# A change to a kernel

A Trainium2 kernel in raw Bass. Each change is traced through the code before it is run; then its result is given, and at the end why.

## The inputs

From the reference program:

~~~python
D_MODEL = 2048
BATCH = 1
SEQ = 256
DEPTH = 1
HEAD_DIM = 128
N_SB_HEADS = 8
N_DSA_HEADS = 8
N_IDX_HEADS = 16
IDX_DIM = 64
ROPE_THETA = 500000.0
ROPE_DIM = HEAD_DIM // 4
IDX_ROPE_DIM = IDX_DIM // 4
MAX_TOPK = 256
D_FF = 5632
CONV_WIDTH = 3
Q_BLOCK = 128
EPS = 1e-6
SB_W = N_SB_HEADS * HEAD_DIM
DSA_W = N_DSA_HEADS * HEAD_DIM
IDX_QW = N_IDX_HEADS * IDX_DIM
IN_SPLITS = (SB_W, SB_W, SB_W, DSA_W, DSA_W, DSA_W, IDX_QW, IDX_DIM, N_IDX_HEADS, D_MODEL, D_MODEL)
IN_COLS = sum(IN_SPLITS)
IN_OFFSETS = tuple(int(v) for v in np.cumsum(IN_SPLITS)[:-1])
kernel_name = "hybrid_stickbreak_dsa_convffn"
_drawn_inputs = setup_inputs
def setup_inputs(seed: int = 0) -> dict:
    key = jax.random.key(seed)
    ks = jax.random.split(key, 13)
    f32 = jnp.float32
    x = jax.random.normal(ks[0], (BATCH, SEQ, D_MODEL), f32)
    positions = jnp.broadcast_to(jnp.arange(SEQ, dtype=jnp.int32), (BATCH, SEQ))
    attn_norm_g = 1.0 + 0.02 * jax.random.normal(ks[1], (D_MODEL,), f32)
    w_in = jax.random.normal(ks[2], (D_MODEL, IN_COLS), f32) * D_MODEL ** -0.5
    q_norm_g = 1.0 + 0.02 * jax.random.normal(ks[3], (HEAD_DIM,), f32)
    k_norm_g = 1.0 + 0.02 * jax.random.normal(ks[4], (HEAD_DIM,), f32)
    w_branch = jax.random.normal(ks[5], (SB_W + DSA_W, D_MODEL), f32) * SB_W ** -0.5
    w_out = jax.random.normal(ks[6], (D_MODEL, D_MODEL), f32) * D_MODEL ** -0.5
    ffn_norm_g = 1.0 + 0.02 * jax.random.normal(ks[7], (D_MODEL,), f32)
    w_up = jax.random.normal(ks[8], (D_MODEL, 2 * D_FF), f32) * D_MODEL ** -0.5
    conv_w = jax.random.normal(ks[9], (CONV_WIDTH, 2 * D_FF), f32) * CONV_WIDTH ** -0.5
    conv_b = 0.01 * jax.random.normal(ks[10], (2 * D_FF,), f32)
    w_down = jax.random.normal(ks[11], (D_FF, D_MODEL), f32) * D_FF ** -0.5
    return {"x": x, "positions": positions, "attn_norm_g": attn_norm_g, "w_in": w_in,
            "q_norm_g": q_norm_g, "k_norm_g": k_norm_g, "w_branch": w_branch, "w_out": w_out,
            "ffn_norm_g": ffn_norm_g, "w_up": w_up, "conv_w": conv_w, "conv_b": conv_b,
            "w_down": w_down}
def setup_inputs(seed=0):
    import zlib
    import numpy as np
    out = dict(_drawn_inputs(seed))
    spreads = {}
    factors = {'attn_norm_g': 3.152, 'q_norm_g': 8.0, 'k_norm_g': 8.0, 'ffn_norm_g': 3.947, 'conv_b': 8.0}
    for name, (base, spread) in spreads.items():
        noise = np.random.default_rng([zlib.crc32(name.encode()), seed]).standard_normal(out[name].shape)
        drawn = base * np.exp(spread * noise) if base else spread * noise
        out[name] = __import__('jax').numpy.asarray(drawn.astype(out[name].dtype))
    for name, factor in factors.items():
        out[name] = (out[name] * factor).astype(out[name].dtype)
    return out
~~~

## The kernel

This version passes the check below. Parts that the changes do not touch are left out, as marked.

~~~python
import math
from collections import namedtuple
import numpy as np
import concourse.bass as bass
from concourse import mybir
from contextlib import ExitStack
def hybrid_layer(nc, x, positions, attn_norm_g, w_in, q_norm_g, k_norm_g, w_branch, w_out,
                 ffn_norm_g, w_up, conv_w, conv_b, w_down, out):
    f32 = mybir.dt.float32
    f32r = mybir.dt.float32r
    i32 = mybir.dt.int32
    ACT = mybir.ActivationFunctionType
# ... lines 13 to 15 left out
    P = 128
    S, D = x.shape[1], x.shape[2]
    TH = S // P
    KT = D // P
# ... lines 20 to 22 left out
    FF = w_down.shape[0]
    FT = FF // P
# ... lines 25 to 30 left out
    GRP = 512
    CK = 2
    CPG = KT // CK
    BLOCK = 2 * GRP
# ... lines 35 to 39 left out
    TAIL_CK = 4
# ... lines 41 to 43 left out
    C_HEADS = C_ROWS + NB * 2 * CPG
    C_GATES = C_HEADS + 4 * CPG
    C_BRANCH = C_GATES + 8 * CPG
    C_OUT = C_BRANCH + 4 * CPG
    C_UP = C_OUT + 4 * CPG
# ... lines 49 to 66 stand in the diff
            chunk += 2 if made is None else 4
        assert all(sorted(s.pair for s in table if s.m == m) == [*range(PAIRS)] for m in range(2))
        return table, chunk
    STEPS, C_END = down_steps()
    S_LIST = [s for s in STEPS if s.made is not None]
    S_COUNT = {s: i for i, s in enumerate(S_LIST)}
    S_LAST = [[s for s in S_LIST if s.m == m][-1] for m in range(2)]
    P_END = [STEPS[PAIRS].chunk, C_END]
# ... lines 75 to 80 left out
    for first in (C_ROWS, C_HEADS, C_GATES, C_BRANCH, C_OUT, C_UP, C_DOWN):
        assert first % SLOTS == 0
# ... lines 83 to 89 left out
    with ctx:
        KB = 1024
# ... lines 92 to 94 left out
        def at(name, shape, offset, dtype=f32):
            assert offset + 4 * int(np.prod(shape)) <= ARENA
            return nc.alloc_sbuf_tensor_at(name, [P, *shape], dtype, offset=base + offset)
        def sem(name):
            return ctx.enter_context(nc.semaphore(name))
# ... lines 100 to 105 left out
        ffT = at("ffT", [FT, 2 * S], 0, f32r)
# ... lines 107 to 109 left out
        raw = [at(f"raw{i}", [2 * GRP], (136 + 4 * i) * KB) for i in range(SLOTS)]
        hi = [at(f"hi{i}", [2 * GRP], (152 + 4 * i) * KB, f32r) for i in range(SLOTS)]
        lo = [at(f"lo{i}", [2 * GRP], (168 + 4 * i) * KB, f32r) for i in range(SLOTS)]
        ident = at("ident", [P], 184 * KB)
        params = at("params", [2 * KT + 4 * 2 * FT], 184 * KB + 512)
# ... lines 115 to 180 left out
        junk2 = at("junk2", [TH, GRP], 40 * KB)
        U0 = A0
        u = [[at(f"u{b}{i}", [S + 2], U0 + (4 * b + i) * 1056) for i in range(4)]
             for b in range(2)]
        conv = [[at(f"conv{b}{i}", [S], U0 + 9 * KB + (2 * b + i) * KB) for i in range(2)]
                for b in range(2)]
# ... lines 187 to 200 stand in the diff
        w_used = sem("w_used")
        x_in = [sem(f"x_in{i}") for i in range(2 * TH)]
        pos_in = sem("pos_in")
        small_in = sem("small_in")
# ... lines 205 to 321 left out
        ffT_done = sem("ffT_done")
        down_full = sem("down_full")
        sum13_done = sem("sum13_done")
        sum2_done = sem("sum2_done")
        sum4_done = sem("sum4_done")
# ... lines 327 to 333 stand in the diff
        y_summed = sem("y_summed")
        stored = sem("stored")
        passed = sem("passed")
        block = ctx.enter_context(nc.Block())
# ... lines 338 to 343 left out
        def wait_full(engine, full, group, count, bank, end):
            if bank < count - 1:
                engine.wait_ge(full, (count - 1) * group + bank + 1)
            else:
                engine.wait_ge(w_used, end)
        @block.sync
        def _(sp):
            def load(slot, dst, src):
                sp.dma_start(dst, src).then_inc(w_landed[slot], 16)
            def load_group(c0, w, step, col, n=CPG, width=GRP, per=CK):
# ... lines 354 to 367 left out
            with sp.Fori(0, NB) as b:
                for g in range(2):
                    load_group(C_ROWS + g * CPG, w_in, 2 * CPG * b,
                               2 * BLOCK + (NB - 1) * BLOCK + g * GRP - BLOCK * b)
            with sp.Fori(0, 4) as g:
                load_group(C_HEADS, w_in, CPG * g, GRP * g)
            with sp.Fori(0, 8) as g:
                load_group(C_GATES, w_in, CPG * g, GATE_AT + GRP * g)
            with sp.Fori(0, 4) as g:
                load_group(C_BRANCH, w_branch, CPG * g, GRP * g)
            with sp.Fori(0, 4) as g:
                load_group(C_OUT, w_out, CPG * g, GRP * g)
            with sp.Fori(0, NU) as n:
                for b in range(2):
                    load_group(C_UP + b * CPG, w_up, 2 * CPG * n, b * FF + GRP * n)
            for i, step in enumerate(STEPS):
                for k in range(2):
                    if i < 2:
                        wait_alone(sp, lo_done, step.raw + k - AHEAD)
                    else:
                        old = STEPS[i - 2]
                        wait_alone(sp, lo_done, old.chunk + k + 1)
                        if old.made is not None:
                            wait_alone(sp, (sum13_done, sum4_done)[k], S_COUNT[old] + 1)
                    kt = 2 * step.pair + k
                    load((step.raw + k) % SLOTS, raw[(step.raw + k) % SLOTS][:, :],
                         w_down[kt * P:(kt + 1) * P, step.m * BLOCK:(step.m + 1) * BLOCK])
# ... lines 395 to 405 left out
        def _(act):
            def split(c0, step=0, slots=1, width=2 * GRP):
                s = c0 % SLOTS
                act.wait_ge(w_landed[s], 16 * (c0 // SLOTS + 1) + 16 * slots * step)
                if c0 >= SLOTS:
                    act.wait_ge(w_used, c0 - SLOTS + 1 + SLOTS * slots * step)
# ... lines 412 to 416 left out
            def rms_copy(k):
                act.wait_ge(rms_full, k + 1)
                act.activation(rms_row[:, :], B[0][:, 0:S], ACT.Copy).then_inc(rms_done, 1)
            def transposed_hi(dst, gain, k, kts):
                for kt in kts:
                    act.wait_ge(xT_full, k * KT + kt + 1)
                    act.activation(dst[:, kt, 0:S], B[kt % 4][:, 0:S], ACT.Copy,
                                   scale=params[:, gain + kt:gain + kt + 1]).then_inc(xT_hi, 1)
# ... lines 425 to 454 left out
            act.activation(params[:, KT:2 * KT + 8 * FT], A[3][:, KT:2 * KT + 8 * FT],
                           ACT.Copy).then_inc(params_done, 1)
            act.wait_ge(w_used, C_ROWS)
            act.activation(tailT[0:TAIL, :], A[2][0:TAIL, S:2 * S], ACT.Copy)\
                .then_inc(tailT_half, 1)
            def rows_body(b, index):
                for g in range(2):
                    for j in range(CPG):
# ... lines 463 to 487 left out
                        if g == 0 and j == 5:
                            act.wait_ge(iqT_full, 1 + b)
                            act.activation(iqT[:, :, :].rearrange("p a s -> p (a s)"),
                                           B[0][:, :], ACT.Copy).then_inc(iqT_hi, 1)
# ... lines 492 to 511 left out
            def column_halves(full, done, bank, dst, group, end, tiles=range(4)):
                for ct in tiles:
                    wait_full(act, full, group, 4, ct, end)
                    act.activation(dst[ct][:, :], bank[ct][:, S:2 * S], ACT.Copy).then_inc(done, 1)
            def heads_body(qk, half):
# ... lines 517 to 528 left out
                for r in range(2):
                    act.wait_ge(qn_T, 2 * i + r + 1)
                    act.activation(qkT[:, ds(NH + 2 * i, 2), r * S:(r + 1) * S],
                                   B[r][:, :].rearrange("p (h s) -> p h s", h=2),
                                   ACT.Copy).then_inc(qkT_done, 1)
# ... lines 534 to 537 left out
            def gates_body(h):
# ... lines 539 to 564 left out
                for full, done, bank, at_head in ((sb_full, sb_hi, B[2], h),
                                                  (ds_full, ds_hi, B[3], NH + h)):
                    act.wait_ge(full, 1 + h + 1)
                    act.activation(oT[:, ds(at_head, 1), 0:S], bank[:, 0:S].unsqueeze(1),
                                   ACT.Copy).then_inc(done, 1)
            with act.Fori(0, NH) as h:
                gates_body(h)
            def merged_hi(n, ct):
                act.wait_ge(mix_done, 4 * n + ct + 1)
                act.activation(mT[:, ds(4 * n + ct, 1), 0:S], br[0][ct][:, :].unsqueeze(1),
                               ACT.Copy).then_inc(mT_hi, 1)
# ... lines 576 to 599 left out
            def out_body(m, first):
                for g in range(2):
                    for j in range(CPG):
# ... lines 603 to 607 left out
                        if not first and g == 0 and j == 0:
                            act.activation(warm[:, :], warm[:, :], ACT.Sqrt).then_inc(passed, 1)
                    for t in range(TH):
                        act.wait_ge(row_done, 4 * m + 2 * g + t + 1)
                        act.wait_ge(ss_done, 2 * TH + 4 * m + 2 * g + t - 1)
                        act.activation(junk2[:, t, :],
                                       y[:, t, ds(GRP * 2 * m + GRP * g, GRP)], ACT.Square,
# ... lines 615 to 617 left out
            def gate_half(n, ct):
                wait_full(act, col_full, 16 + n, 4, ct, C_UP + CPG + 2 * CPG * n)
                act.activation(u[0][ct][:, 2:S + 2], A[ct][:, S:2 * S], ACT.Copy)\
                    .then_inc(part_done, 1)
            def val_half(n, ct):
                wait_full(act, bcol_full, 4 + n, 4, ct, C_UP + 2 * CPG + 2 * CPG * n)
                act.activation(u[1][ct][:, 2:S + 2], B[ct][:, S:2 * S], ACT.Copy)\
                    .then_inc(bpart_done, 1)
            def gate_silu(n, ct):
                e = 4 * n + ct
                act.wait_ge(gate_w0, e + 1)
                act.activation(silu[ct][:, :], conv[0][ct % 2][:, :], ACT.Silu,
                               bias=params[:, ds(2 * KT + 3 * 2 * FT + e, 1)])\
                    .then_inc(silu_done, 1)
            def ff_hi(n, ct):
                e = 4 * n + ct
                act.wait_ge(act_done, e + 1)
                act.activation(ffT[:, ds(e, 1), 0:S], conv[1][ct % 2][:, :].unsqueeze(1),
                               ACT.Copy).then_inc(ffT_hi, 1)
# ... lines 637 to 664 left out
            def down_hi(c, src, width=2 * GRP):
                act.wait_ge(w_used, c - SLOTS + 1)
                act.activation(hi[c % SLOTS][:, 0:width], src[:, 0:width], ACT.Copy)\
                    .then_inc(hi_done, 1)
                up_step(NU, c - C_DOWN - AHEAD)
# ... lines 670 to 684 stand in the diff
                        down_hi(step.chunk + k, weights_in(step.raw + k))
            def down_summed(step):
                down_hi(step.chunk, weights_in(step.raw), GRP)
                down_hi(step.chunk + 1, weights_in(step.raw + 1))
                act.wait_ge(sum13_done, S_COUNT[step] + 1)
                down_hi(step.chunk + 2, sum13)
                act.wait_ge(sum2_done, S_COUNT[step] + 1)
                act.wait_ge(sum4_done, S_COUNT[step] + 1)
                down_hi(step.chunk + 3, sum24)
            def copy_p1(m):
# ... lines 695 to 709 stand in the diff
            def split(c0, step=0, slots=1, width=2 * GRP):
                s = c0 % SLOTS
                dve.wait_ge(hi_done, c0 + 1 + SLOTS * slots * step)
                dve.tensor_tensor(lo[s][:, 0:width], raw[s][:, 0:width],
                                  hi[s][:, 0:width].bitcast(f32), ALU.subtract)\
                    .then_inc(lo_done, 1)
            def mean_squares(k, parts):
                dve.wait_ge(ss_done, 2 * TH + 4 * TH * k)
                dve.tensor_reduce(var2[:, :], ss[:, :, 0:parts], AX.X, ALU.add)\
                    .then_inc(var_done, 1)
                dve.wait_ge(var_done, 2 * k + 1)
                dve.tensor_scalar(var2[:, :], var2[:, :], 1.0 / D, EPS, ALU.mult, ALU.add)\
# ... lines 722 to 729 left out
            def transposed_lo(dst, gain, k, kts):
                for kt in kts:
                    dve.wait_ge(xT_hi, k * KT + kt + 1)
                    dve.scalar_tensor_tensor(
                        dst[:, kt, S:2 * S], B[kt % 4][:, 0:S],
                        params[:, gain + kt:gain + kt + 1], dst[:, kt, 0:S].bitcast(f32),
                        ALU.mult, ALU.subtract).then_inc(xT_lo, 1)
# ... lines 737 to 742 left out
            def angles():
# ... lines 744 to 750 left out
                for q in range(2):
                    then(dve.tensor_scalar(turn[:, q, :, :], ang[:, q, :, :], 1.0 / (2 * math.pi),
                                           0.25 * q, ALU.mult, ALU.add))
                then(dve.tensor_scalar(turn[:, :, :, :], turn[:, :, :, :], ROUND, None, ALU.add))
                then(dve.tensor_scalar(turn[:, :, :, :], turn[:, :, :, :], -ROUND, None, ALU.add))
                def flat(t):
                    return t[:, :, :, :].rearrange("p a b c -> p (a b c)")
                for piece in (TWO_PI_A, TWO_PI_B, TWO_PI_C):
                    then(dve.scalar_tensor_tensor(flat(ang), flat(turn), -piece, flat(ang),
                                                  ALU.mult, ALU.add))
                then(dve.tensor_scalar(ang[:, 1, :, :], ang[:, 1, :, :], math.pi / 2, None,
                                       ALU.add))
# ... lines 763 to 789 left out
            def rows_body(b, index):
                for g in range(2):
                    for j in range(CPG):
# ... lines 793 to 813 left out
                        if index and g == 0 and j == 5:
                            dve.wait_ge(iqT_hi, b)
                            dve.tensor_tensor(iqT_lo[:, :, :].rearrange("p a s -> p (a s)"),
                                              B[0][:, :], iqT[:, :, :].bitcast(f32)
                                              .rearrange("p a s -> p (a s)"),
                                              ALU.subtract).then_inc(iqT_done, 1)
                        if index and g == 1 and j in (2, 6):
                            pair = j // 4
                            for h in range(2):
                                for t, k0, k1 in halves:
# ... lines 824 to 826 left out
                                    dve.scalar_tensor_tensor(
                                        scores[:, k0:k1], relu[pair][:, h, k0:k1],
                                        wix[:, t, ds(4 * (b - 1) + k, 1)], scores[:, k0:k1],
                                        ALU.mult, ALU.add).then_inc(score_add, 1)
# ... lines 831 to 835 left out
            def column_sums(ready, done, bank, halves_, count, dst, tiles=range(4)):
                for ct in tiles:
                    dve.wait_ge(ready, count + ct + 1)
                    dve.tensor_tensor(dst(ct), bank[ct][:, 0:S].unsqueeze(1),
                                      halves_[ct][:, :].unsqueeze(1), ALU.add).then_inc(done, 1)
# ... lines 841 to 853 left out
            def heads_body(qk, half):
                i = 2 * qk + half
                for j in range(CPG):
                    split(C_HEADS + AHEAD + j, i, CPG // SLOTS)
                    if j == 1:
                        dve.wait_ge(sq_done, i + 1)
                        dve.tensor_reduce(ms[:, :], sq[:, :, :, :].rearrange(
                            "p r h d -> p (r h) d"), AX.X, ALU.add).then_inc(ms_done, 1)
# ... lines 862 to 888 left out
            def gates_body(h):
                for j in range(CPG):
# ... lines 891 to 903 left out
                    if j == 2:
                        dve.wait_ge(ln_done, h + 1)
                        dve.scalar_tensor_tensor(stay[:, :], B[0][:, 0:KEYS], 0.0, soft[:, :],
                                                 ALU.max, ALU.add).then_inc(stay_raw, 1)
# ... lines 908 to 965 left out
            def u_sum(b, n, ct):
                ready, full_at, done = ((part_done, 64, col_done), (bpart_done, 16, bcol_done))[b]
                dve.wait_ge(ready, full_at + 4 * n + ct + 1)
                dve.tensor_tensor(u[b][ct][:, 2:S + 2], (A, B)[b][ct][:, 0:S],
                                  u[b][ct][:, 2:S + 2], ALU.add).then_inc(done, 1)
            def neighbours(b, n, ct):
                e = 4 * n + ct
                w2, w1, w0 = ((gate_w2, gate_w1, gate_w0), (val_w2, val_w1, val_w0))[b]
                for k, before, done in ((1, w2, w1), (0, w1, w0)):
                    column = 2 * KT + 2 * FT * k + b * FT
                    dve.wait_ge(before, e + 1)
                    dve.scalar_tensor_tensor(conv[b][ct % 2][:, :], u[b][ct][:, k:k + S],
                                             params[:, ds(column + e, 1)], conv[b][ct % 2][:, :],
                                             ALU.mult, ALU.add).then_inc(done, 1)
            def ff_lo(n, ct):
                e = 4 * n + ct
                dve.wait_ge(ffT_hi, e + 1)
                dve.tensor_tensor(ffT[:, ds(e, 1), S:2 * S], conv[1][ct % 2][:, :].unsqueeze(1),
                                  ffT[:, ds(e, 1), 0:S].bitcast(f32), ALU.subtract)\
                    .then_inc(ffT_done, 1)
# ... lines 986 to 1013 left out
            def down_lo(c, src, width=2 * GRP):
                s = c % SLOTS
                dve.wait_ge(hi_done, c + 1)
                dve.tensor_tensor(lo[s][:, 0:width], src[:, 0:width],
                                  hi[s][:, 0:width].bitcast(f32), ALU.subtract)\
                    .then_inc(lo_done, 1)
                up_step(NU, c - C_DOWN - AHEAD)
            def weights(r):
                return raw[r % SLOTS]
            def sums13(step):
                for r in (step.raw, step.raw + 1):
                    dve.wait_ge(w_landed[r % SLOTS], 16 * (r // SLOTS + 1))
                if S_COUNT[step]:
                    dve.wait_ge(lo_done, S_LIST[S_COUNT[step] - 1].chunk + 3)
                b1, b2 = weights(step.raw), weights(step.raw + 1)
                dve.tensor_tensor(sum13[:, 0:GRP], b1[:, 0:GRP], b1[:, GRP:2 * GRP], ALU.add)
                dve.tensor_tensor(sum13[:, GRP:2 * GRP], b1[:, GRP:2 * GRP], b2[:, GRP:2 * GRP],
                                  ALU.add).then_inc(sum13_done, 1)
            def sums24(step):
                n, b2 = S_COUNT[step] + 1, weights(step.raw + 1)
# ... lines 1034 to 1053 stand in the diff
                cols = quarter(m, t, h)
# ... lines 1055 to 1071 stand in the diff
                add_to(m, 0, 1, u2_sum[:, :], ALU.subtract)
                dve.wait_ge(y_summed, summed(m, "21q4" if m == 0 else "u3"))
                add_to(m, 1, 0, u3_sum[:, :])
                dve.wait_ge(y_summed, summed(m, "22e8" if m == 0 else "22v5"))
                add_to(m, 1, 1, u3_sum[:, :], ALU.subtract)
            def add_direct(m):
                before = ("11p1", "12v5", None, "22v5") if m == 0 else \
                    ("11p1", "12u2", "21u3", "22u3")
                for t in range(TH):
                    for h in range(2):
                        o = 2 * t + h
# ... lines 1083 to 1119 stand in the diff
            add_direct(1)
        @block.gpsimd
        def _(pool):
            pool.memset(rows_in[:, :, :], 0.0).then_inc(rows_zero, 1)
# ... lines 1124 to 1137 left out
            pool.dma_start(rows_in[0:2 * FT, 2:5, :], conv_w.rearrange("k (t p) -> t k p", p=P))\
                .then_inc(conv_in, 16)
            pool.dma_start(rows_in[0:2 * FT, 5, :], conv_b.rearrange("(t p) -> t p", p=P))\
# ... lines 1141 to 1145 left out
            for i, f in enumerate(FREQS):
# ... lines 1147 to 1152 left out
            def rotate(dst, src, rot, cos, sin, heads, half, sem_mid, count, sem_end):
# ... lines 1154 to 1162 left out
                pool.tensor_tensor(dst, rot[:, 0], rot[:, 1], ALU.add).then_inc(sem_end, 1)
# ... lines 1164 to 1244 left out
            def mix_body(n, last):
# ... lines 1246 to 1254 left out
                for ct in range(4):
# ... lines 1256 to 1261 left out
                    pool.tensor_tensor(br[0][ct][:, :], br[0][ct][:, :], br[1][ct][:, :],
                                       ALU.add).then_inc(mix_done, 1)
# ... lines 1264 to 1266 left out
            def column(first, e):
                return params[:, ds(first + e, 1)].to_broadcast([P, S])
            CONV_B = 2 * KT + 3 * 2 * FT
            def begin(b, n, ct, ready, at_, done):
                e = 4 * n + ct
                if not isinstance(e, int) or e >= 2:
                    pool.wait_ge((silu_done, ffT_done)[b], e - 1)
                pool.wait_ge(ready, at_ + e + 1)
# ... lines 1275 to 1277 left out
                pool.tensor_tensor(conv[b][ct % 2][:, :], u[b][ct][:, 2:S + 2],
                                   column(2 * KT + 2 * FT * 2 + b * FT, e), ALU.mult)\
# ... lines 1280 to 1283 left out
            def val_tiles(n):
                for ct in range(4):
# ... lines 1286 to 1289 left out
                    pool.tensor_tensor(c, c, column(CONV_B + FT, e), ALU.add)\
# ... lines 1291 to 1295 left out
            gate_tiles(0)
            val_tiles(0)
            gate_tiles(1)
            with pool.Fori(2, NU) as n:
# ... lines 1300 to 1329 stand in the diff
                return pe.matmul(o, l, r, start=start, stop=stop, skip_group_check=True)
            def rows_chunk(c, slot, src, kts, width, outs, first, last, free, full):
                n = len(kts)
                wh = hi[slot][:, 0:n * width].rearrange("p (k c) -> p k c", k=n)
                wl = lo[slot][:, 0:n * width].rearrange("p (k c) -> p k c", k=n)
                pe.wait_ge(lo_done, c)
                for o, (bank, t, c0, c1) in enumerate(outs):
                    if first and free is not None:
                        free(o)
                    out_ = bank[:, 0:c1 - c0]
                    for j, kt in enumerate(kts):
                        xh = src[:, kt, t * P:(t + 1) * P]
                        xl = src[:, kt, S + t * P:S + (t + 1) * P]
                        mm(out_, xh, wh[:, j, c0:c1], first and j == 0, False)
# ... lines 1344 to 1347 left out
                i.then_inc(w_used, 1)
            def cols_chunk(c, slot, src, kts, bank, first, last, free, full):
# ... lines 1350 to 1352 left out
                for ct in range(4):
                    if first and free is not None:
                        free(ct)
                    cs = slice(ct * P, (ct + 1) * P)
                    for j, kt in enumerate(kts):
                        if not (first and j == 0):
                            mm(bank[ct][:, 0:S], wl[:, j, cs], src[:, kt, 0:S], False, False)
                        i = mm(bank[ct][:, :], wh[:, j, cs], src[:, kt, :], first and j == 0,
                               last and j == CK - 1)
                        if first and j == 0:
                            mm(bank[ct][:, 0:S], wl[:, j, cs], src[:, kt, 0:S], False, False)
                    if last and ct < 3:
                        i.then_inc(full, 1)
                i.then_inc(w_used, 1)
            def transposes(k, kts, src):
                for kt in kts:
                    if kt >= 4:
                        pe.wait_ge(xT_lo, k * KT + kt - 3)
                    for t in range(TH):
                        i = pe.transpose(B[kt % 4][:, t * P:(t + 1) * P],
                                         src[:, t, kt * P:(kt + 1) * P], ident[:, :])
# ... lines 1374 to 1382 left out
            def keep_warm(count):
                for _ in range(count):
                    pe.transpose(A[0][:, 0:P], ident[:, :], ident[:, :])
# ... lines 1386 to 1388 left out
            pe.transpose(A[3][:, 0:KT], rows_in[0:KT, 0, :], ident[0:KT, 0:KT])\
# ... lines 1390 to 1393 left out
            for c in range(C_ROWS):
# ... lines 1395 to 1403 left out
                for j in range(TAIL_CK):
                    kt = TAIL_CK * c + j
                    mm(A[2][0:TAIL, :], wh[:, j, :], hT[:, kt, :], kt == 0, False)
                    i = mm(A[2][0:TAIL, 0:S], wl[:, j, :], hT[:, kt, 0:S], False, kt == KT - 1)
                i.then_inc(w_used, 1)
# ... lines 1409 to 1411 left out
            for k in range(4):
                at_ = 2 * KT + 2 * FT * k
# ... lines 1414 to 1554 left out
            for m in range(2):
                for g in range(2):
# ... lines 1557 to 1561 left out
                    for j in range(CPG):
                        if m == 0 and g == 0:
                            pe.wait_ge(mT_done, CK * (j + 1))
                        rows_chunk(C_OUT + CPG * (2 * m + g) + j + 1, j % SLOTS, mT,
                                   range(CK * j, CK * (j + 1)), GRP,
                                   [(A[2 * g + t], t, 0, GRP) for t in range(TH)], j == 0,
# ... lines 1568 to 1572 left out
            def up_body(n):
# ... lines 1574 to 1584 left out
                for b in range(2):
                    for j in range(CPG):
                        if first_pair and b == 0:
                            pe.wait_ge(xT_lo, KT + CK * (j + 1))
                        cols_chunk(C_UP + b * CPG + 2 * CPG * n + j + 1, j % SLOTS, h2T,
                                   range(CK * j, CK * (j + 1)), (A, B)[b], j == 0,
# ... lines 1591 to 1601 left out
            def down_product(m, bank, c, half, xh, xl, last=False):
                o = banks.index(bank)
                first = (m, o) not in touched
                touched.add((m, o))
                if first and m == 0:
                    if o < 4:
                        pe.wait_ge(col_done, 64 + 4 * NU)
                    else:
                        pe.wait_ge(bcol_done, 16 + 4 * NU)
                elif first:
                    pe.wait_ge(y_summed, summed(0, ("11p2", "12v3", "21q4", "22e8", "11p1",
                                                    "22v5", "u2", "u3")[o]))
                    if o == 4:
                        pe.wait_ge(p1_copied, 1)
                cols = slice(half * GRP, (half + 1) * GRP)
                wh, wl = hi[c % SLOTS][:, cols], lo[c % SLOTS][:, cols]
                mm(bank[:, :], xh, wh, first, False)
                mm(bank[:, :], xl, wh, False, False)
                return mm(bank[:, :], xh, wl, False, last)
            def ff_part(kt, t):
                return ffT[:, kt, t * P:(t + 1) * P], ffT[:, kt, S + t * P:S + (t + 1) * P]
            def down_plain(step, last):
                for k in range(2):
                    c, kt = step.chunk + k, 2 * step.pair + k
                    end = last and k == 1
                    pe.wait_ge(lo_done, c + 1)
                    if step.m == 0:
# ... lines 1629 to 1653 stand in the diff
                else:
                    down_summed(step)
_INS = ["x", "positions", "attn_norm_g", "w_in", "q_norm_g", "k_norm_g", "w_branch", "w_out",
        "ffn_norm_g", "w_up", "conv_w", "conv_b", "w_down"]
# ... lines 1658 to 1672 left out
~~~

## The check

Each version is built for the chip and then run in the instruction-level simulator with its race detector on. The run must end, and the outputs must be finite and agree with the reference within bounds. A version can fail by a data race, a semaphore race, a deadlock, NaN or inf, wrong values, a read of memory that it has not written, or a refusal by the build. The simulator fills memory that was never written with NaN and refuses most reads of bytes that still belong to an earlier tile. The race detector takes semaphore waits and drains, with what follows from them, as order. Queue order serves between TensorE's matmuls and transposes, except in the row-tile case below; on another engine it does not order a compute instruction's write after an earlier compute instruction's read, whatever the distance. It also counts as data races, when nothing orders them, two engines on one PSUM bank and 32-partition quadrant, reads included; two matmuls from different row tiles of one tiling mode into one bank and quadrant; and two Pool instructions in which different Q7 cores both read or both write the same 16 partitions, the cores being counted from each operand's start partition. A wait on an engine's compute instruction covers its earlier compute instructions. Most reads of SBUF or PSUM bytes last written under another tensor's name are refused, padding included.

## Change 1, to the kernel above

~~~diff
--- before.py
+++ after.py
@@ -49,18 +49,20 @@
     NU = FF // GRP
     C_DOWN = C_UP + NU * 2 * CPG
     PAIRS = FT // 2
-    EARLY = 6
-    SUMMED = [*range(EARLY, EARLY + 8), 0, 1, 2]
+    BATCHES = [(6, 2, 3), (8, 2, 7), (10, 2, 11), (12, 1, 15), (0, 2, 26), (2, 1, 30)]
+    SUMMED = [k + j for k, n, _ in BATCHES for j in range(n)]
     Step = namedtuple("Step", "m pair made chunk raw")
     def down_steps():
-        first = [(0, k, None) for k in range(EARLY)]
-        rest = [k for k in range(EARLY, PAIRS) if k not in SUMMED]
-        for i, k in enumerate(rest):
-            first += [(0, SUMMED[i], i), (0, k, None)]
+        first = [(0, k, None) for k in range(6)]
+        rest = [k for k in range(13, PAIRS)]
+        for i in range(7):
+            first += [(0, SUMMED[i], i), (0, rest[i], None)]
+        first += [(0, k, None) for k in rest[7:]]
         rest = [k for k in range(PAIRS) if k not in SUMMED]
-        second = []
-        for i, k in enumerate(rest):
-            second += [(1, SUMMED[i], i), (1, k, None)]
+        second = [(1, rest[0], None)]
+        for i in range(10):
+            second += [(1, SUMMED[i], i), (1, rest[i + 1], None)]
+        second += [(1, rest[11], None)]
         table, chunk = [], C_DOWN
         for i, (m, pair, made) in enumerate(first + second):
             table.append(Step(m, pair, made, chunk, C_DOWN + 2 * i))
@@ -187,14 +189,21 @@
         silu = [at(f"silu{i}", [S], U0 + (13 + i) * KB) for i in range(4)]
         sum13 = at("sum13", [2 * GRP], 104 * KB)
         sum24 = at("sum24", [2 * GRP], 108 * KB)
-        left_at = {k: (112 + 3 * (k - EARLY) if k >= EARLY else 186 + 3 * k) * KB for k in SUMMED}
-        left = {k: at(f"left{k}", [3, 2, P], left_at[k], f32r) for k in SUMMED}
-        whole = {k: at(f"whole{k}", [2, S], left_at[k]) for k in SUMMED}
-        left_raw = [at("left_raw0", [4, P], 204 * KB), at("left_raw1", [4, P], 196 * KB)]
-        u2_sum = at("u2_sum", [GRP], 198 * KB)
-        u3_sum = at("u3_sum", [GRP], 200 * KB)
+        left_at = [(112 + 3 * i if i < 7 else 186 + 3 * (i - 7)) * KB for i in range(len(SUMMED))]
+        FIRST_OF = [sum(n for _, n, _ in BATCHES[:b]) for b in range(len(BATCHES))]
+        leftb = [at(f"leftb{b}", [n, 3, 2, P], left_at[FIRST_OF[b]], f32r)
+                 for b, (_, n, _) in enumerate(BATCHES)]
+        whole = [at(f"whole{b}", [n, 2, S], left_at[FIRST_OF[b]])
+                 for b, (_, n, _) in enumerate(BATCHES)]
+        left_raw = [at(f"left_raw{b}", [n, 4, P], (108 if b == 0 else 196) * KB)
+                    for b, (_, n, _) in enumerate(BATCHES)]
+        u2_sum = at("u2_sum", [GRP], 200 * KB)
+        u3_sum = at("u3_sum", [GRP], 202 * KB)
+        def ff_pairs(k, n):
+            return ffT[:, 2 * k:2 * (k + n), :].rearrange("p (b k) (q s) -> p b k q s", b=n, q=2)
         banks = [ctx.enter_context(nc.psum_tensor(f"bank{i}", [P, 512], f32)) for i in range(8)]
         A, B = banks[:4], banks[4:]
+        DIRECT, PARTIAL = (A, B), (B, A)
         w_landed = [sem(f"w_landed{i}") for i in range(SLOTS)]
         hi_done = sem("hi_done")
         lo_done = sem("lo_done")
@@ -327,7 +336,8 @@
         whole_done = sem("whole_done")
         left1_raw = sem("left1_raw")
         left2_raw = sem("left2_raw")
-        left_full = sem("left_full")
+        left3_raw = sem("left3_raw")
+        left4_raw = sem("left4_raw")
         left_hi = sem("left_hi")
         left_done = sem("left_done")
         p1_copied = sem("p1_copied")
@@ -670,15 +680,13 @@
             def weights_in(r):
                 act.wait_ge(w_landed[r % SLOTS], 16 * (r // SLOTS + 1))
                 return raw[r % SLOTS]
-            def left_hi_part(i):
-                k = SUMMED[i]
-                act.wait_ge(left_full, i + 1)
-                if k < EARLY:
-                    act.wait_ge(w_used, STEPS[k].chunk + 2)
-                act.activation(ffT[:, 2 * k, P:S], left_raw[i % 2][:, 0, :], ACT.Copy)\
-                    .then_inc(left_hi, 1)
-                act.activation(left[k][:, :, 0, :], left_raw[i % 2][:, 1:4, :], ACT.Copy)\
-                    .then_inc(left_hi, 1)
+            def left_hi_part(b):
+                k, n, _ = BATCHES[b]
+                act.wait_ge(left4_raw, b + 1)
+                if k < 6:
+                    act.wait_ge(w_used, STEPS[k + n - 1].chunk + 2)
+                act.activation(ff_pairs(k, n)[:, :, 0, 0, P:S], left_raw[b][:, :, 0, :], ACT.Copy)                    .then_inc(left_hi, 1)
+                act.activation(leftb[b][:, :, :, 0, :], left_raw[b][:, :, 1:4, :], ACT.Copy)                    .then_inc(left_hi, 1)
             def down_plain(step):
                 for k in range(2):
                     if step.chunk + k >= C_DOWN + AHEAD:
@@ -695,15 +703,16 @@
                 act.wait_ge(w_used, S_LAST[m].chunk + 1)
                 if m == 1:
                     act.wait_ge(y_summed, summed(0, "12u2"))
-                act.activation(u2_sum[:, :], B[0][:, :], ACT.Copy).then_inc(p1_copied, 1)
+                act.activation(u2_sum[:, :], PARTIAL[m][0][:, :], ACT.Copy).then_inc(p1_copied, 1)
             for i, step in enumerate(STEPS):
                 if step.made is None:
                     down_plain(step)
                 else:
                     down_summed(step)
-                if i >= EARLY - 1 and i % 2 == 1 and (i - EARLY + 1) // 2 < len(SUMMED):
-                    left_hi_part((i - EARLY + 1) // 2)
-                if i in (PAIRS - 1, 2 * PAIRS - 1):
+                for b, (_, _, at_step) in enumerate(BATCHES):
+                    if i == at_step:
+                        left_hi_part(b)
+                if i in (19, 42):
                     copy_p1(step.m)
         @block.vector
         def _(dve):
@@ -1034,20 +1043,38 @@
                 dve.wait_ge(sum13_done, n)
                 if n > 1:
                     dve.wait_ge(lo_done, S_LIST[n - 2].chunk + 4)
+                else:
+                    dve.wait_ge(left_done, 2)
                 dve.tensor_tensor(sum24[:, 0:GRP], sum13[:, 0:GRP], b2[:, GRP:2 * GRP], ALU.add)\
                     .then_inc(sum2_done, 1)
                 dve.wait_ge(sum2_done, n)
                 dve.tensor_tensor(sum24[:, GRP:2 * GRP], sum24[:, 0:GRP], b2[:, 0:GRP], ALU.add)\
                     .then_inc(sum4_done, 1)
-            def left_lo_part(i):
-                k = SUMMED[i]
-                dve.wait_ge(left_hi, 2 * i + 2)
-                dve.tensor_tensor(ffT[:, 2 * k, S + P:2 * S], left_raw[i % 2][:, 0, :],
-                                  ffT[:, 2 * k, P:S].bitcast(f32), ALU.subtract)\
-                    .then_inc(left_done, 1)
-                dve.tensor_tensor(left[k][:, :, 1, :], left_raw[i % 2][:, 1:4, :],
-                                  left[k][:, :, 0, :].bitcast(f32), ALU.subtract)\
-                    .then_inc(left_done, 1)
+            def left_sums(b):
+                k, n, _ = BATCHES[b]
+                f, d = whole[b], left_raw[b]
+                a = ff_pairs(k, n).bitcast(f32)
+                if b == 0:
+                    dve.wait_ge(w_used, C_DOWN)
+                if b == 1:
+                    dve.wait_ge(ffT_done, FT)
+                if b > 0:
+                    dve.wait_ge(left_done, 2 * b)
+                dve.tensor_tensor(f[:, :, :, :], a[:, :, :, 0, :], a[:, :, :, 1, :], ALU.add)                    .then_inc(whole_done, 1)
+                dve.wait_ge(whole_done, b + 1)
+                dve.tensor_tensor(d[:, :, 0, :], f[:, :, 0, P:S], f[:, :, 1, P:S], ALU.subtract)                    .then_inc(left1_raw, 1)
+                dve.tensor_tensor(d[:, :, 2, :], f[:, :, 0, 0:P], f[:, :, 0, P:S], ALU.subtract)                    .then_inc(left3_raw, 1)
+                dve.wait_ge(left1_raw, b + 1)
+                dve.tensor_tensor(d[:, :, 1, :], d[:, :, 0, :], f[:, :, 0, 0:P], ALU.subtract)                    .then_inc(left2_raw, 1)
+                dve.wait_ge(left2_raw, b + 1)
+                dve.tensor_tensor(d[:, :, 3, :], d[:, :, 1, :], f[:, :, 1, 0:P], ALU.add)                    .then_inc(left4_raw, 1)
+            def left_lo_part(b):
+                k, n, _ = BATCHES[b]
+                dve.wait_ge(left_hi, 2 * b + 2)
+                dve.tensor_tensor(ff_pairs(k, n)[:, :, 0, 1, P:S], left_raw[b][:, :, 0, :],
+                                  ff_pairs(k, n)[:, :, 0, 0, P:S].bitcast(f32), ALU.subtract)                    .then_inc(left_done, 1)
+                dve.tensor_tensor(leftb[b][:, :, :, 1, :], left_raw[b][:, :, 1:4, :],
+                                  leftb[b][:, :, :, 0, :].bitcast(f32), ALU.subtract)                    .then_inc(left_done, 1)
             def quarter(m, t, h):
                 return y[:, t, m * BLOCK + h * GRP:m * BLOCK + (h + 1) * GRP]
             def add_to(m, t, h, term, op=ALU.add):
@@ -1055,17 +1082,17 @@
                 dve.tensor_tensor(cols, cols, term, op).then_inc(y_summed, 1)
             def add_p1(m):
                 dve.wait_ge(p1_copied, m + 1)
-                add_to(m, 0, 0, B[0][:, :])
+                add_to(m, 0, 0, PARTIAL[m][0][:, :])
             def add_v5(m):
                 dve.wait_ge(w_used, S_LAST[m].chunk + 3)
-                add_to(m, 0, 1, B[1][:, :])
-                add_to(m, 1, 1, B[1][:, :])
+                add_to(m, 0, 1, PARTIAL[m][1][:, :])
+                add_to(m, 1, 1, PARTIAL[m][1][:, :])
             def make_u2_u3(m):
                 dve.wait_ge(w_used, S_LAST[m].chunk + 4)
-                dve.tensor_tensor(u2_sum[:, :], B[2][:, :], u2_sum[:, :], ALU.add)\
+                dve.tensor_tensor(u2_sum[:, :], PARTIAL[m][2][:, :], u2_sum[:, :], ALU.add)\
                     .then_inc(y_summed, 1)
                 dve.wait_ge(y_summed, summed(m, "u2"))
-                dve.tensor_tensor(u3_sum[:, :], B[3][:, :], u2_sum[:, :], ALU.add)\
+                dve.tensor_tensor(u3_sum[:, :], PARTIAL[m][3][:, :], u2_sum[:, :], ALU.add)\
                     .then_inc(y_summed, 1)
             def add_u2_u3(m):
                 dve.wait_ge(y_summed, summed(m, "12v3" if m == 0 else "12v5"))
@@ -1083,37 +1110,39 @@
                         if before[o] is not None:
                             dve.wait_ge(y_summed, summed(m, before[o]))
                         wait_full(dve, down_full, m, 4, o, P_END[m])
-                        add_to(m, t, h, A[o][:, :])
+                        add_to(m, t, h, DIRECT[m][o][:, :])
             def down_plain(step, after):
                 for k in range(2):
                     if step.chunk + k >= C_DOWN + AHEAD:
                         down_lo(step.chunk + k, weights(step.raw + k))
                     if after is not None:
                         (sums13, sums24)[k](after)
-            def down_summed(step, combine):
+            def down_summed(step):
                 down_lo(step.chunk, weights(step.raw), GRP)
-                if combine:
-                    add_v5(0)
                 down_lo(step.chunk + 1, weights(step.raw + 1))
-                if combine:
-                    make_u2_u3(0)
                 down_lo(step.chunk + 2, sum13)
-                if combine:
-                    add_direct(0)
                 down_lo(step.chunk + 3, sum24)
-                if combine:
-                    add_u2_u3(0)
             for i, step in enumerate(STEPS):
                 if step.made is None:
                     after = STEPS[i + 1] if i + 1 < len(STEPS) else None
                     down_plain(step, after if after is not None and after.made is not None
                                else None)
                 else:
-                    down_summed(step, i == PAIRS)
-                if i >= EARLY - 1 and i % 2 == 1 and (i - EARLY + 1) // 2 < len(SUMMED):
-                    left_lo_part((i - EARLY + 1) // 2)
-                if i in (PAIRS - 1, 2 * PAIRS - 1):
-                    add_p1(step.m)
+                    down_summed(step)
+                for b, (_, _, at_step) in enumerate(BATCHES):
+                    if i == at_step:
+                        left_sums(b)
+                    if i == at_step + (1 if b == 0 else 2):
+                        left_lo_part(b)
+                if i == 20:
+                    add_p1(0)
+                    add_v5(0)
+                    make_u2_u3(0)
+                if i == PAIRS:
+                    add_direct(0)
+                if i == PAIRS + 2:
+                    add_u2_u3(0)
+            add_p1(1)
             add_v5(1)
             make_u2_u3(1)
             add_u2_u3(1)
@@ -1300,30 +1329,6 @@
                 val_tiles(n - 1)
                 gate_tiles(n)
             val_tiles(NU - 1)
-            def left_sums(i):
-                k = SUMMED[i]
-                f, d = whole[k], left_raw[i % 2]
-                if i == 0:
-                    pool.wait_ge(w_used, C_DOWN)
-                if i == 1:
-                    pool.wait_ge(ffT_done, FT)
-                if i >= 2:
-                    pool.wait_ge(left_done, 2 * (i - 1))
-                pool.tensor_tensor(f[:, :, :], ffT[:, 2 * k:2 * k + 2, 0:S].bitcast(f32),
-                                   ffT[:, 2 * k:2 * k + 2, S:2 * S].bitcast(f32), ALU.add)\
-                    .then_inc(whole_done, 1)
-                pool.wait_ge(whole_done, i + 1)
-                pool.tensor_tensor(d[:, 0, :], f[:, 0, P:S], f[:, 1, P:S], ALU.subtract)\
-                    .then_inc(left1_raw, 1)
-                pool.tensor_tensor(d[:, 2, :], f[:, 0, 0:P], f[:, 0, P:S], ALU.subtract)
-                pool.wait_ge(left1_raw, i + 1)
-                pool.tensor_tensor(d[:, 1, :], d[:, 0, :], f[:, 0, 0:P], ALU.subtract)\
-                    .then_inc(left2_raw, 1)
-                pool.wait_ge(left2_raw, i + 1)
-                pool.tensor_tensor(d[:, 3, :], d[:, 1, :], f[:, 1, 0:P], ALU.add)\
-                    .then_inc(left_full, 1)
-            for i in range(len(SUMMED)):
-                left_sums(i)
         @block.tensor
         def _(pe):
             def mm(o, l, r, start, stop):
@@ -1629,25 +1634,29 @@
                         pe.wait_ge(ffT_done, kt + 1)
                     for t in range(TH):
                         for h in range(2):
-                            i = down_product(step.m, A[2 * t + h], c, h, *ff_part(kt, t), end)
+                            i = down_product(step.m, DIRECT[step.m][2 * t + h], c, h, *ff_part(kt, t), end)
                             if end and (t, h) != (1, 1):
                                 i.then_inc(down_full, 1)
                     i.then_inc(w_used, 1)
             def down_summed(step):
                 m, c, k, end = step.m, step.chunk, step.pair, step is S_LAST[step.m]
-                s2, s3, s4 = [(left[k][:, j, 0, :], left[k][:, j, 1, :]) for j in range(3)]
+                near, far = DIRECT[m], PARTIAL[m]
+                batch = [b for b in range(len(BATCHES)) if FIRST_OF[b] <= step.made][-1]
+                at_ = step.made - FIRST_OF[batch]
+                s2, s3, s4 = [(leftb[batch][:, at_, j, 0, :], leftb[batch][:, at_, j, 1, :])
+                              for j in range(3)]
                 pe.wait_ge(lo_done, c + 1)
-                down_product(m, B[0], c, 0, *ff_part(2 * k, 0), end).then_inc(w_used, 1)
+                down_product(m, far[0], c, 0, *ff_part(2 * k, 0), end).then_inc(w_used, 1)
                 pe.wait_ge(lo_done, c + 2)
-                down_product(m, A[0], c + 1, 0, *ff_part(2 * k + 1, 0))
-                pe.wait_ge(left_done, 2 * step.made + 2)
-                down_product(m, A[1], c + 1, 1, *s4).then_inc(w_used, 1)
+                down_product(m, near[0], c + 1, 0, *ff_part(2 * k + 1, 0))
+                pe.wait_ge(left_done, 2 * batch + 2)
+                down_product(m, near[1], c + 1, 1, *s4).then_inc(w_used, 1)
                 pe.wait_ge(lo_done, c + 3)
-                down_product(m, B[1], c + 2, 0, *ff_part(2 * k, 1), end)
-                down_product(m, B[3], c + 2, 1, *s3, end).then_inc(w_used, 1)
+                down_product(m, far[1], c + 2, 0, *ff_part(2 * k, 1), end)
+                down_product(m, far[3], c + 2, 1, *s3, end).then_inc(w_used, 1)
                 pe.wait_ge(lo_done, c + 4)
-                down_product(m, B[2], c + 3, 0, *s2, end)
-                down_product(m, A[2], c + 3, 1, *ff_part(2 * k + 1, 1)).then_inc(w_used, 1)
+                down_product(m, far[2], c + 3, 0, *s2, end)
+                down_product(m, near[2], c + 3, 1, *ff_part(2 * k + 1, 1)).then_inc(w_used, 1)
             for i, step in enumerate(STEPS):
                 if step.made is None:
                     down_plain(step, i in (PAIRS - 1, 2 * PAIRS - 1))
~~~

### Trace

1. Hunks in order.
 - Steps table: `BATCHES`, `SUMMED`, `down_steps`; changes the pair order, `chunk`, `made`.
 - Allocations: `leftb`, `whole`, `left_raw` become per-batch; `u2_sum`/`u3_sum` move to 200/202 KB; `ff_pairs`, `DIRECT`, `PARTIAL` are added.
 - Semaphores: `left_full` goes; `left3_raw`, `left4_raw` arrive.
 - ACT: `left_hi_part(b)`, `copy_p1` on `PARTIAL[m][0]`, at steps 19 and 42.
 - DVE: `sums24` gains a wait; `left_sums` arrives; `left_lo_part(b)`; adds on `PARTIAL`/`DIRECT`; combining moves to steps 20, 22, 24 and the tail.
 - Pool: `left_sums` removed.
 - PE: bank choice by m, `leftb` operands, `left_done` target per batch.

2. Table. FT=44, PAIRS=22. First half: pairs 0..5 at steps 0–5, then (6,13),(7,14)…(12,19) at steps 6–19, then 20 and 21. Second half: `rest` = 3,4,5,13..21 (12 pairs); step 22 is pair 3, steps 23..42 alternate summed and plain, step 43 is pair 21. Each half holds all 22 pairs, so the assert holds. With C = C_DOWN: step 6 at C+12, step 18 at C+48, step 21 at C+56, step 22 at C+58, step 23 at C+60, step 41 at C+114, step 43 at C+120. `S_LAST` is steps 18 and 41; `P_END` is C+58 and C+122.

3. Raw slots and sums. Each summed step follows a plain one (5→6, 7→8, 22→23, 40→41), so `sums13`/`sums24` run before each. Loads for step i wait on step i-2's `lo_done` and, if it was summed, on `sum13_done`/`sum4_done`. The new neighbours 19, 20, 21, 22 (all plain) need only `lo_done`. Closed.

4. Batch sizes. `FIRST_OF` = 0,2,4,6,7,9. `leftb` takes 3 KiB per pair: 112–118, 118–124, 124–130, 130–133, 186–192, 192–195. `left_raw` b0 is 108–112; the others 196–200. u2/u3 take 200–204; the old code reached 206 KB inside `ARENA`. Nothing among these overlaps except `left_raw0` with `sum24` (108–112), and `whole` with `leftb` on purpose.

5. `left_raw0` against `sum24`: can the first `sums24` at step 5 overwrite live data? `left_lo_part(0)` runs at i=4, and `dve.wait_ge(left_done, 2)` precedes the write. `left_lo_part(0)` itself waited `left_hi` 2, so ACT's reads are ordered too. Closed by that added wait.

6. `left_sums(0)` at i=3 reads `ffT` kt 12..15 after `w_used >= C_DOWN`. That wait covers PE's earlier waits on freed banks, hence DVE's `u_sum` of late groups and the `ff_lo` of early groups before it. The tenants of 104–136 KB are in left-out lines; PE reads of the up phase are all covered by `w_used` C_DOWN. The old code wrote 112 KB under the same wait.

7. `left_sums(1)` waits `ffT_done` 44 on DVE at i=7. Does DVE wait on itself for work issued later? `up_step` is left out. In the passing code, though, DVE at i=7 ran `left_lo_part(1)`, which needed `left_hi` 4, thus `left_full` 2, thus Pool's `ffT_done` FT. So DVE had issued all 44 by the end of step 7. Chunks through step 7 (C+17) are unchanged, so the new wait can be met.

8. Does the wait cover older tenants of 196–204 KB? The `ff_lo` of e=43 follows `ffT_hi` 44, which follows `act_done` 44, so earlier conv reads, silu work and products precede it wherever U0 lies. `left_raw1` is written after it. ACT's `u2_sum` write at i=19 follows `left4_raw`, itself after it. Other tenants of those bytes are in unseen lines.

9. ACT at i=3 waits `left4_raw` 1 while DVE must finish step 3. Could DVE's step 3 need later ACT work? `lo` up to C+7 needs `hi_done` C+8, issued by ACT before the block. The last group's tail work sits in `up_step`, whose lines are left out; both engines call it with the same index at the same chunk. The old ACT had a similar block at i=5 on Pool. The printed lines show no cycle; a small doubt stays. The later blocks at 7, 11, 15, 26, 30 need only DVE's own step.

10. Inside `left_sums`: sum → `whole_done`; d0 → `left1_raw`; d1 → `left2_raw`; d3 → `left4_raw`. d2's `left3_raw` has no waiter. Does ACT read d2 unordered? ACT waits `left4_raw` b+1, a later DVE instruction, and a wait on an engine's compute instruction covers its earlier compute instructions. ACT's overwrite of `whole` bytes through `leftb` is after DVE's last `whole` read for the same reason. All four quarters of d are written under its own name, and both halves of `leftb` under that name. Reuse of 196 KB waits `left_done` 2b. Closed.

11. Operands. `ff_pairs` gives [P,n,2,2,S]; `a[:, :, :, 0, :]` is [n,2,S], matching `whole`; `[:, :, 0, 0, P:S]` is [n,128], the old `ffT[:, 2k, P:S]`. `leftb[:, :, :, 1, :]` is [n,3,128] against `left_raw[:, :, 1:4, :]`. Three free dims fit the three 3-D patterns that the Trainium skill's vector scalar-operand page gives for the two-tensor form. Every SBUF input starts at partition 0, so the quadrant hazard does not arise.

12. Destroyed `ffT` halves. Batches 0–3 alter pairs 6..12, which are used only in summed steps. Batches 4 and 5 alter pairs 0,1,2 after `w_used` C+4 and C+6, their only plain use. PE waits `left_done` 2, 4, 6, 8 at steps 6, 10, 14, 18, produced at i=4, 9, 13, 17; batches 4 and 5 come at 28 and 32 for steps 37 and 41. `at_` stays within n. Closed.

13. PSUM bank swap. Step 22 opens B with start: B[0] waits "11p1" and `p1_copied`, B[1] "22v5", B[2] "u2", B[3] "u3", all issued by DVE at i=20. Those in turn wait at most `w_used` C+52, and DVE has made lo through C+55, so PE gets there. Step 23 opens A[0..3] after "11p2", "12v3", "22e8", "21q4", issued at i=22 by `add_direct(0)`, which waits `w_used` C+58, needing lo C+58 only. No cycle. The Trainium skill's PSUM page forbids two engines on one bank and quadrant; each bank's reader here has its `y_summed` count waited before the next matmul. Both m=0 readers of B[0] are in sequence by `p1_copied`.

14. `y_summed` order. `summed` is left out, so it must be the old order: p1, v5 twice, u2, u3, direct four, u-adds three for m=0; p1, v5, u2, u3, u-adds, direct for m=1. The new calls at 20, 22, 24 and the tail give exactly that order.

15. Tail. `copy_p1(1)` at i=42 waits C+115, where ACT already passed C+116, and "12u2" of m=0 from i=24. `down_full` rises 3 per half at steps 21 and 43, matching `wait_full`. `add_direct(1)` reads B after C_END or its count. Stop flags for A at step 41 and for B at step 43 agree.

16. Weighing. No printed line yields a race, cycle or wrong operand. The riskiest new access is DVE's `left_raw0` at 108 KB, shared with `sum24` and closed by `dve.wait_ge(left_done, 2)`. Remaining doubt lies in left-out `up_step` lines (a hang at i=3) and unseen tenants of 202–204 KB. The forecast is a pass.

Verdict before the run: it passes the check (chance of passing: 83 in 100).

### Result

The version passed the check. It also gave the right result on a Trainium2 chip.

## Why change 1 passed

A near version read memory that it had not written, or went out of bounds:

~~~text
RuntimeError: Attempt to read data for sbuf tensor ffP_206 (id: 164) accessed memory that's potentially conflicting with
  - ffT_55 (line 99, 
~~~

From that version to this one:

~~~diff
--- before.py
+++ after.py
@@ -190,6 +190,5 @@
         sum13 = at("sum13", [2 * GRP], 104 * KB)
         sum24 = at("sum24", [2 * GRP], 108 * KB)
-        left_at = [(112 + 3 * i if i < 8 else 186 + 3 * (i - 8)) * KB for i in range(len(SUMMED))]
-        left = [at(f"left{i}", [3, 2, P], left_at[i], f32r) for i in range(len(SUMMED))]
+        left_at = [(112 + 3 * i if i < 7 else 186 + 3 * (i - 7)) * KB for i in range(len(SUMMED))]
         FIRST_OF = [sum(n for _, n, _ in BATCHES[:b]) for b in range(len(BATCHES))]
         leftb = [at(f"leftb{b}", [n, 3, 2, P], left_at[FIRST_OF[b]], f32r)
@@ -201,5 +200,6 @@
         u2_sum = at("u2_sum", [GRP], 200 * KB)
         u3_sum = at("u3_sum", [GRP], 202 * KB)
-        ffP = at("ffP", [PAIRS, 2, 2, S], 0, f32r)
+        def ff_pairs(k, n):
+            return ffT[:, 2 * k:2 * (k + n), :].rearrange("p (b k) (q s) -> p b k q s", b=n, q=2)
         banks = [ctx.enter_context(nc.psum_tensor(f"bank{i}", [P, 512], f32)) for i in range(8)]
         A, B = banks[:4], banks[4:]
@@ -686,5 +686,5 @@
                 if k < 6:
                     act.wait_ge(w_used, STEPS[k + n - 1].chunk + 2)
-                act.activation(ffP[:, k:k + n, 0, 0, P:S], left_raw[b][:, :, 0, :], ACT.Copy)                    .then_inc(left_hi, 1)
+                act.activation(ff_pairs(k, n)[:, :, 0, 0, P:S], left_raw[b][:, :, 0, :], ACT.Copy)                    .then_inc(left_hi, 1)
                 act.activation(leftb[b][:, :, :, 0, :], left_raw[b][:, :, 1:4, :], ACT.Copy)                    .then_inc(left_hi, 1)
             def down_plain(step):
@@ -1054,5 +1054,5 @@
                 k, n, _ = BATCHES[b]
                 f, d = whole[b], left_raw[b]
-                a = ffP[:, k:k + n, :, :, :].bitcast(f32)
+                a = ff_pairs(k, n).bitcast(f32)
                 if b == 0:
                     dve.wait_ge(w_used, C_DOWN)
@@ -1072,6 +1072,6 @@
                 k, n, _ = BATCHES[b]
                 dve.wait_ge(left_hi, 2 * b + 2)
-                dve.tensor_tensor(ffP[:, k:k + n, 0, 1, P:S], left_raw[b][:, :, 0, :],
-                                  ffP[:, k:k + n, 0, 0, P:S].bitcast(f32), ALU.subtract)                    .then_inc(left_done, 1)
+                dve.tensor_tensor(ff_pairs(k, n)[:, :, 0, 1, P:S], left_raw[b][:, :, 0, :],
+                                  ff_pairs(k, n)[:, :, 0, 0, P:S].bitcast(f32), ALU.subtract)                    .then_inc(left_done, 1)
                 dve.tensor_tensor(leftb[b][:, :, :, 1, :], left_raw[b][:, :, 1:4, :],
                                   leftb[b][:, :, :, 0, :].bitcast(f32), ALU.subtract)                    .then_inc(left_done, 1)
@@ -1641,11 +1641,13 @@
             def down_summed(step):
                 m, c, k, end = step.m, step.chunk, step.pair, step is S_LAST[step.m]
-                near, far, made = DIRECT[m], PARTIAL[m], left[step.made]
-                s2, s3, s4 = [(made[:, j, 0, :], made[:, j, 1, :]) for j in range(3)]
+                near, far = DIRECT[m], PARTIAL[m]
+                batch = [b for b in range(len(BATCHES)) if FIRST_OF[b] <= step.made][-1]
+                at_ = step.made - FIRST_OF[batch]
+                s2, s3, s4 = [(leftb[batch][:, at_, j, 0, :], leftb[batch][:, at_, j, 1, :])
+                              for j in range(3)]
                 pe.wait_ge(lo_done, c + 1)
                 down_product(m, far[0], c, 0, *ff_part(2 * k, 0), end).then_inc(w_used, 1)
                 pe.wait_ge(lo_done, c + 2)
                 down_product(m, near[0], c + 1, 0, *ff_part(2 * k + 1, 0))
-                batch = [b for b in range(len(BATCHES)) if FIRST_OF[b] <= step.made][-1]
                 pe.wait_ge(left_done, 2 * batch + 2)
                 down_product(m, near[1], c + 1, 1, *s4).then_inc(w_used, 1)
~~~

The easiest place to break was the five-dimensional view of `ffT` that the batched arithmetic needs. The check states the rule: most reads of SBUF or PSUM bytes last written under another tensor's name are refused.

The near version built that view as a second tensor, `ffP = at("ffP", [PAIRS, 2, 2, S], 0, f32r)`, over the bytes of `ffT`, which also starts at offset 0. The bytes had been written as `ffT`. The likely first refused read is `a = ffP[:, k:k + n, :, :, :].bitcast(f32)` in `left_sums(0)`. The message names both tensors, not the instruction.

Here `ff_pairs` only rearranges `ffT`, so the reads by DVE and PE and the write-backs by ACT and DVE keep one name.

The near version held a second name fault, not run because the first stopped it: PE read `left[step.made]` while ACT and DVE wrote `leftb`. This version reads `leftb[batch][:, at_, j, 0, :]`.

Its layout was also unsafe. With `i < 8`, batch 4 began at 133 KB and its 6 KiB ended at 139 KB, inside `raw0` at 136 KB. With `i < 7` it takes 186 to 192 KB. Reuse of the `left_raw` bytes is ordered by `left_done`, including the new wait before `sum24` takes over the bytes of `left_raw0`.

The trace in hindsight. The outcome was right, but the name rule was closed only in part: step 10 decided it for `leftb` ("under that name"), and no step tested it for the `ff_pairs` view of `ffT`.

Step 4's "Nothing among these overlaps except" is false: `left_raw1` to `left_raw5` all start at 196 KB. Its "the others 196–200" is also false for batches 3 and 5, whose 2 KiB end at 198 KB.

Step 9's "need only DVE's own step" is false: ACT at 26 also waits `w_used` C+4 and at 30 C+6.

Step 13 pairs A[2] and A[3] wrongly if "A[0..3]" is read in order: they wait "21q4" and "22e8". Its "all issued by DVE at i=20" is false for `p1_copied`, which ACT increments in `copy_p1(0)` at i=19.

Steps 6, 7, 8, 9, 13 and 14 leaned on left-out lines. The pass settles the hang doubt and the 202 to 204 KB doubt.

To carry over. When a change needs a new shape over bytes already written, check that it is a rearranged view of the same tensor and that every reader uses the name the writers used; then add up each batch's whole extent, not just its start.
